# A change to a kernel

A Trainium2 kernel in raw Bass. Each change is traced through the code before it is run; then its result is given, and at the end why.

## The inputs

From the reference program:

~~~python
D_MODEL = 1024
BATCH = 1
SEQ = 256
DEPTH = 2
N_A_LAYERS = (DEPTH + 1) // 2
N_B_LAYERS = DEPTH // 2
N_DENSE = (DEPTH + 1) // 2
N_MOE = DEPTH // 2
MLA_HEADS = 8
QK_NOPE = 128
QK_ROPE = 64
V_HEAD = 128
Q_LORA = 384
KV_LORA = 256
ROPE_THETA = 10000.0
Q_BLOCK = 128
SWA_HEADS = 16
SWA_KV_HEADS = 2
SWA_HEAD_DIM = 64
WINDOW = 128
BLOCK = 128
REL_BUCKETS = 32
REL_MAX_DIST = 128
D_FF = 2816
N_EXPERTS = 8
TOP_K = 2
D_FF_EXPERT = 3584
EPS = 1e-6
NEG_INF = -1e30
kernel_name = "yoco_mla_swa_sink_t5_moe_trunk"
_drawn_inputs = setup_inputs
def setup_inputs(seed: int = 0) -> dict:
    key = jax.random.key(seed)
    ks = iter(jax.random.split(key, 40))
    f32 = jnp.float32
    def w(shape, fan_in):
        return jax.random.normal(next(ks), shape, f32) * (fan_in ** -0.5)
    def gain(shape):
        return 1.0 + 0.1 * jax.random.normal(next(ks), shape, f32)
    def small(shape, s=0.02):
        return s * jax.random.normal(next(ks), shape, f32)
    x = jax.random.normal(next(ks), (BATCH, SEQ, D_MODEL), f32)
    offset = jax.random.randint(next(ks), (BATCH, 1), 0, 1024, dtype=jnp.int32)
    positions = (offset + jnp.arange(SEQ, dtype=jnp.int32)[None, :]).astype(jnp.int32)
    kvw = SWA_KV_HEADS * SWA_HEAD_DIM
    return {
        "x": x,
        "positions": positions,
        "mla_w_in": w((N_A_LAYERS, D_MODEL, Q_LORA + KV_LORA + QK_ROPE), D_MODEL),
        "mla_g_q": gain((N_A_LAYERS, Q_LORA)),
        "mla_g_kv": gain((N_A_LAYERS, KV_LORA)),
        "mla_w_uq": w((N_A_LAYERS, Q_LORA, MLA_HEADS * (QK_NOPE + QK_ROPE)), Q_LORA),
        "mla_w_ukv": w((N_A_LAYERS, KV_LORA, MLA_HEADS * (QK_NOPE + V_HEAD)), KV_LORA),
        "mla_w_o": w((N_A_LAYERS, MLA_HEADS * V_HEAD, D_MODEL), MLA_HEADS * V_HEAD),
        "kv_g": gain((D_MODEL,)),
        "kv_w": w((D_MODEL, 2 * kvw), D_MODEL),
        "kv_b": small((2 * kvw,)),
        "swa_w_q": w((N_B_LAYERS, D_MODEL, SWA_HEADS * SWA_HEAD_DIM), D_MODEL),
        "swa_b_q": small((N_B_LAYERS, SWA_HEADS * SWA_HEAD_DIM)),
        "swa_sinks": small((N_B_LAYERS, SWA_HEADS), 0.5),
        "swa_w_o": w((N_B_LAYERS, SWA_HEADS * SWA_HEAD_DIM, D_MODEL), SWA_HEADS * SWA_HEAD_DIM),
        "swa_b_o": small((N_B_LAYERS, D_MODEL)),
        "rel_bias": small((REL_BUCKETS, SWA_HEADS), 0.5),
        "g_attn": gain((DEPTH, D_MODEL)),
        "g_ffn": gain((DEPTH, D_MODEL)),
        "ffn_w_gate": w((N_DENSE, D_MODEL, D_FF), D_MODEL),
        "ffn_w_up": w((N_DENSE, D_MODEL, D_FF), D_MODEL),
        "ffn_w_down": w((N_DENSE, D_FF, D_MODEL), D_FF),
        "moe_w_router": w((N_MOE, D_MODEL, N_EXPERTS), D_MODEL),
        "moe_w_gate": w((N_MOE, N_EXPERTS, D_MODEL, D_FF_EXPERT), D_MODEL),
        "moe_w_up": w((N_MOE, N_EXPERTS, D_MODEL, D_FF_EXPERT), D_MODEL),
        "moe_w_down": w((N_MOE, N_EXPERTS, D_FF_EXPERT, D_MODEL), D_FF_EXPERT),
        "g_final": gain((D_MODEL,)),
    }
def setup_inputs(seed=0):
    import zlib
    import numpy as np
    out = dict(_drawn_inputs(seed))
    spreads = {}
    factors = {'swa_b_q': 5.837, 'swa_sinks': 7.107}
    for name, (base, spread) in spreads.items():
        noise = np.random.default_rng([zlib.crc32(name.encode()), seed]).standard_normal(out[name].shape)
        drawn = base * np.exp(spread * noise) if base else spread * noise
        out[name] = __import__('jax').numpy.asarray(drawn.astype(out[name].dtype))
    for name, factor in factors.items():
        out[name] = (out[name] * factor).astype(out[name].dtype)
    return out
~~~

## The kernel

This version passes the check below. Parts that the changes do not touch are left out, as marked.

~~~python
from contextlib import ExitStack
import numpy as np
import concourse.bass as bass
from concourse import mybir
ALU = mybir.AluOpType
ACT = mybir.ActivationFunctionType
AX = mybir.AxisListType
F32 = mybir.dt.float32
F32R = mybir.dt.float32r
BF16 = mybir.dt.bfloat16
I32 = mybir.dt.int32
U32 = mybir.dt.uint32
P = 128
D = 1024
KD = D // P
S = 256
TT = S // P
# ... lines 18 to 23 left out
AH, KVH, HD = 16, 2, 64
G = AH // KVH
# ... lines 26 to 31 left out
NE, DFE = 8, 3584
# ... lines 33 to 36 left out
SLOTS = 96
NARROW = 64
REST = SLOTS - NARROW
SWEEPS = -(-S // SLOTS)
ITEMS_MAX = NE * SWEEPS
# ... lines 42 to 46 left out
FIRST_AT = 12
C_ID, C_TRI, C_ONE, C_MLA, C_WIN, C_IOTA = 0, 128, 256, 384, 768, 1024
C_E8 = C_IOTA + SLOTS
C_THR = C_E8 + NE
C_INV = C_THR + 1
# ... lines 52 to 58 stand in the diff
C2 = float(np.float32(np.round((TWO_PI - 6.28125) * 2 ** 20) / 2 ** 20))
C3 = float(np.float32(TWO_PI - 6.28125 - np.round((TWO_PI - 6.28125) * 2 ** 20) / 2 ** 20))
PI_LO = float(np.nextafter(np.float32(np.pi), np.float32(0)))
def constants():
    c = np.zeros((P, C_N), np.float32)
# ... lines 64 to 72 left out
    c[:, C_IOTA:C_IOTA + SLOTS] = np.arange(SLOTS)
    c[:, C_E8:C_E8 + NE] = np.arange(NE)
# ... lines 75 to 81 left out
class Semaphores:
    def __init__(self, sem):
# ... lines 84 to 86 left out
        self.smalls_loaded = sem("smalls_loaded")
# ... lines 88 to 104 left out
        self.rstd_ready = sem("rstd_ready")
        self.xn_ready = sem("xn_ready")
        self.xT_mm = sem("xT_mm")
        self.xT_ready = sem("xT_ready")
# ... lines 109 to 167 left out
        self.sp_ready = sem("sp_ready")
        self.spT_mm = sem("spT_mm")
        self.spT_ready = sem("spT_ready")
        self.spv_mm = sem("spv_mm")
# ... lines 172 to 177 stand in the diff
        self.gate_exp = sem("gate_exp")
        self.route_cum_mm = sem("route_cum_mm")
        self.counts_ready = sem("counts_ready")
        self.piece_landed = [sem("piece_landed%d" % n) for n in range(LAPS)]
        self.ahead_loaded = sem("ahead_loaded")
        self.gu_read = sem("gu_read")
        self.gu_mm = sem("gu_mm")
        self.sg_ready = sem("sg_ready")
        self.hh_ready = sem("hh_ready")
        self.tr_mm = sem("tr_mm")
        self.hhT_ready = sem("hhT_ready")
        self.down_mm = sem("down_mm")
        self.y_ready_a = sem("y_ready_a")
        self.y_ready_v = sem("y_ready_v")
# ... lines 192 to 197 stand in the diff
        self.sgt_mm = sem("sgt_mm")
        self.sgt_ready = sem("sgt_ready")
        self.scat_mm = sem("scat_mm")
        self.h_added = sem("h_added")
def build(nc, x, positions, w_in, g_q, g_kv, w_uq, w_ukv, w_o, kv_g, kv_w, kv_b, swa_w_q, swa_b_q,
          swa_sinks, swa_w_o, swa_b_o, rel_bias, g_attn, g_ffn, f_gate, f_up, f_down, w_router,
          e_gate, e_up, e_down, g_final, consts, out):
    with ExitStack() as ctx:
# ... lines 206 to 212 left out
        ps = ctx.enter_context(nc.psum_tensor("ps", [P, 8, 512], F32))
# ... lines 214 to 216 left out
        h = sb("h", [P, TT, D])
        xn = sb("xn", [P, TT, D])
        xT = sb("xT", [P, KD, S])
# ... lines 220 to 222 left out
        vecs = sb("vecs", [V_N, P])
        vecT = sb("vecT", [P, V_N])
        pos_i = sb("pos_i", [P, TT], I32)
        pos_f = sb("pos_f", [P, TT])
        stat = sb("stat", [P, 16])
        wr = sb("wr", [P, KD, NE])
# ... lines 229 to 233 left out
        order = sb("order", [P, NE], I32)
        place_of = sb("place_of", [P, 8, NE])
        place_of2 = sb("place_of2", [P, 8, NE])
# ... lines 237 to 240 left out
        ident = cst[:, C_ID:C_ID + P]
# ... lines 242 to 290 left out
        SWO_BANK = (5, 3, 0, 1)
        T_BANK = ((6, 7, 6), (0, 1, 2))
        GATHER_BANK, DOWN_BANK = 4, 6
# ... lines 294 to 298 left out
        grow = carve(D)
# ... lines 300 to 308 left out
        xgT = carve(KD * SLOTS, "p (k n) -> p k n", k=KD)
# ... lines 310 to 412 left out
        def down_row(r):
            c0 = (place(2 * LAPS) + D * r) % (LAPS * PIECE)
            return whole[:, c0:c0 + D]
        def down_pieces(r):
            return range(2 * LAPS + D * r // PIECE, 2 * LAPS + (D * r + D - 1) // PIECE + 1)
        def last_down_row(m):
            return (PIECE * (m + 1 - 2 * LAPS) - 1) // D
# ... lines 420 to 438 left out
        def _(sp):
            for t, landed in enumerate((s.x_loaded0, s.x_loaded1)):
                sp.dma_start(h[:, t, :], x[0, t * P:(t + 1) * P, :]).then_inc(landed, 16)
            loads = [
                (vecs[V_GA0:V_GA0 + 8, :], g_attn[0].rearrange("(k n) -> k n", n=P)),
                (vecs[V_GF0:V_GF0 + 8, :], g_ffn[0].rearrange("(k n) -> k n", n=P)),
                (vecs[V_GA1:V_GA1 + 8, :], g_attn[1].rearrange("(k n) -> k n", n=P)),
                (vecs[V_KVG:V_KVG + 8, :], kv_g.rearrange("(k n) -> k n", n=P)),
                (vecs[V_GQ:V_GQ + 3, :], g_q[0].rearrange("(k n) -> k n", n=P)),
                (vecs[V_GKV:V_GKV + 2, :], g_kv[0].rearrange("(k n) -> k n", n=P)),
# ... lines 449 to 454 stand in the diff
            for dst, src in loads:
                sp.dma_start(dst, src, allow_slow_non_contiguous=dst.dtype == I32).then_inc(s.smalls_loaded, 16)
            for n, (name, src, k, cols, _, _) in enumerate(stream):
                old = earlier_fill(n, slot_of[n])
                if old is not None:
                    sp.wait_ge(stream[old][4], stream[old][5])
                sp.dma_start(w_of(name), src).then_inc(slot_landed[slot_of[n]], 16)
# ... lines 462 to 466 left out
            def room_for(i, m, first):
                if m < LAPS:
                    if not first:
                        sp.wait_ge(s.down_mm, i * (2 * TILES) + (last_down_row(m + 2 * LAPS) + 2 - 2 * TILES))
# ... lines 471 to 480 left out
                if k < KD - 1:
                    sp.wait_ge(s.gu_read, i * (2 * KD - 2) + (half * (KD - 1) + k + 2))
                else:
                    sp.wait_ge(s.gu_mm, i * 8 + (4 * half + 5))
# ... lines 485 to 496 left out
            with sp.Fori(1, NE) as i:
                load_item(i, sp.value_load(order[0:1, bass.ds(i, 1)], min_val=0, max_val=NE - 1), False)
# ... lines 499 to 507 left out
        def _(pool):
# ... lines 509 to 518 left out
            def rstd(dst, src, n=1):
                done[0] += 1
                pool.wait_ge(s.ms_ready, done[0])
                nc.gpsimd.tensor_tensor(stat[:, dst:dst + n], stat[:, src:src + n], cst[:, C_MH:C_MH + n], ALU.pow).then_inc(s.rstd_ready, 1)
# ... lines 523 to 527 left out
            for dst, src in more:
                pool.dma_start(dst, src).then_inc(s.biasrows_loaded, 16)
# ... lines 530 to 540 left out
            pool.dma_start(bo_row, swa_b_o[0:1, :].to_broadcast([P, D])).then_inc(s.rel_loaded, 16)
            pool.dma_start(grow, g_ffn[1:2, :].to_broadcast([P, D])).then_inc(s.rel_loaded, 16)
            pool.wait_ge(s.rel_loaded, 16 * 10)
            pool.wait_ge(s.xn_ready, 6)
# ... lines 545 to 547 left out
            pool.wait_ge(s.swo_mm, 4)
            pool.dma_start(gfin, g_final.rearrange("(a n) -> a n", a=1).to_broadcast([P, D])).then_inc(s.rel_loaded, 16)
            pool.wait_ge(s.ahead_loaded, 32)
            pool.wait_ge(s.gu_read, 2)
# ... lines 552 to 555 left out
        def _(act):
            def squares(t):
                act.activation(xn[:, t, :], h[:, t, :], ACT.Square, accum_out=stat[:, t:t + 1]).then_inc(s.ssq_ready, 1)
# ... lines 559 to 563 left out
            act.copy(vecT[:], ps[:, 0, 0:V_N]).then_inc(s.vecT_ready, 1)
# ... lines 565 to 567 left out
            for t in range(TT):
                act.wait_ge(s.latq_mm, t + 1)
                act.activation(cq[:, t, :], ps[:, 4 + t, 0:QL], ACT.Square, accum_out=stat[:, t:t + 1]).then_inc(s.ssq_ready, 1)
            for t in range(TT):
                act.wait_ge(s.latkv_mm, t + 1)
                act.activation(ckv[:, t, :], ps[:, 6 + t, 0:KVL], ACT.Square, accum_out=stat[:, 6 + t:7 + t]).then_inc(s.ssq_ready, 1)
            for u in range(8):
                if u == 2:
# ... lines 576 to 579 left out
                    act.copy(krT, ps[:, 1, 0:S]).then_inc(s.krT_ready, 1)
                act.wait_ge(s.qk_mm, u + 1)
                dst = qT if u < 4 else kT
                act.copy(dst[:, 2 * (u % 4):2 * (u % 4) + 2, :], ps[:, QK_BANK[u], :].rearrange("p (k n) -> p k n", k=2)).then_inc(s.qk_ready, 1)
            for n in range(4):
                t, half = n // 2, n % 2
                act.wait_ge(s.ukv_v_mm, n + 1)
                act.copy(v_rows[:, t, half * 512:(half + 1) * 512], ps[:, n, :]).then_inc(s.v_ready, 1)
            for i in range(MH + 1):
# ... lines 589 to 595 left out
                if i >= 1:
# ... lines 597 to 599 left out
                    act.copy(pT[:, (i - 1) % 2, :], ps[:, 4 + (i - 1) % 2, 0:3 * P]).then_inc(s.pT_ready, 1)
            def w_hi_part(q):
# ... lines 602 to 605 left out
                act.copy(hi, w).then_inc(s.whi_ready, 1)
            w_hi_part(0)
            w_hi_part(1)
            for t in range(TT):
                act.wait_ge(s.h_attn0, 2 * t + 2)
                squares(t)
                for b in range(2):
                    act.wait_ge(s.xg_ready, 2 * t + b + 1)
                    act.copy(xT_hi[:, 4 * b:4 * b + 4, t * P:(t + 1) * P], x_gained(t, b)).then_inc(s.xhi_ready, 1)
            for q in range(2, NU + 2):
# ... lines 616 to 625 left out
                for c, t in rows_T_of(q - 2):
# ... lines 627 to 629 left out
                    act.copy(hidden_T_place(fhhT_hi, c, t), hidden_T_bank(c, t)).then_inc(s.fhhT_hi_ready, 1)
# ... lines 631 to 635 left out
            for t in range(TT):
                act.wait_ge(s.sv_mm, t + 1)
                act.copy(sv[:, t, :], ps[:, 7 if t == 0 else 5, 0:P]).then_inc(s.sv_ready, 1)
            def sq_evac(u):
                act.wait_ge(s.sq_mm, u + 1)
                for j in range(2):
                    g = 2 * u + j
                    act.activation(sqT[:, g, :], ps[:, Q_BANK[u], j * S:(j + 1) * S], ACT.Identity, bias=gcol(V_BQ, g)).then_inc(s.sq_ready, 1)
# ... lines 644 to 651 left out
            def spT_evac(i):
# ... lines 653 to 655 left out
                act.copy(spT[:, i % 2, :], ps[:, i % 2, 0:3 * P]).then_inc(s.spT_ready, 1)
            def swa_out(i):
# ... lines 658 to 660 left out
                act.copy(soT[part:part + 64, 4 * v + g // 2, :], ps[part:part + 64, 6 + i % 2, 0:S]).then_inc(s.soT_ready, 1)
# ... lines 662 to 683 left out
            for t in range(TT):
                act.wait_ge(s.h_attn1, 2 * t + 2)
                squares(t)
            act.wait_ge(s.gate_arg, 1)
            act.activation(rt[:, :, 49:50], rt[:, :, 48:49], ACT.Exp).then_inc(s.gate_exp, 1)
            def silu_part(i, n, narrow):
                c, a = n % 4, n % 2
                act.wait_ge(s.gu_mm, i * 8 + (n + 2))
                act.wait_ge(s.hh_ready, i * 8 + max(n - 1, 0) + 1)
                if narrow:
# ... lines 694 to 697 left out
                act.activation(sg[64:SLOTS, a, :], ps[SLOTS:P, c, 0:CH], ACT.Silu).then_inc(s.sg_ready, 1)
            def hhT_evac(i, half, n, narrow):
                act.wait_ge(s.tr_mm, i * 6 + (3 * half + n + 2))
                m = NARROW if narrow else SLOTS
                j0, j1 = GROUPS[n]
                src = ps[:, T_BANK[half][n], 0:(j1 - j0) * SLOTS].rearrange("p (j n) -> p j n", j=j1 - j0)
                act.copy(hhT[:, half, j0:j1, 0:m], src[:, :, 0:m]).then_inc(s.hhT_ready, 1)
            act.sem_inc(s.sg_ready, 1)
# ... lines 706 to 711 stand in the diff
            items = act.value_load(n_items[0:1, 0:1], min_val=NE, max_val=ITEMS_MAX)
            def act_item(i, narrow):
                act.wait_ge(s.sgt_mm, i + 2)
                act.copy(sgt[0:SLOTS].rearrange("p t n -> p (t n)"), ps[0:SLOTS, 7, 0:S]).then_inc(s.sgt_ready, 1)
                for half in range(2):
                    for c in range(4):
                        silu_part(i, 4 * half + c, narrow)
                    for n in range(3):
                        hhT_evac(i, half, n, narrow)
                act.wait_ge(s.gath_mm, i + 3)
                act.copy(xgT[:, 4:8, :].rearrange("p k n -> p (k n)"), ps[:, GATHER_BANK + 1, 0:4 * SLOTS]).then_inc(s.xgT_ready_a, 1)
                act.wait_ge(s.down_mm, i * (2 * TILES) + (2 * TILES + 1))
                if narrow:
                    act.copy(ysb[0:NARROW, 0:512], ps[0:NARROW, DOWN_BANK, :]).then_inc(s.y_ready_a, 1)
                    return
                act.copy(ysb[NARROW:SLOTS, 512:1024], ps[SLOTS:P, DOWN_BANK, :]).then_inc(s.act_chain, 1)
                act.copy(ysb[0:SLOTS, 0:512], ps[0:SLOTS, DOWN_BANK, :]).then_inc(s.y_ready_a, 1)
# ... lines 729 to 734 left out
            for t in range(TT):
                act.wait_ge(s.h_added, items * 4 + (2 * t + 3))
                act.activation(xT[:].rearrange("p k n -> p (k n)")[:, t * D:(t + 1) * D], h[:, t, :], ACT.Square,
                               accum_out=stat[:, t:t + 1]).then_inc(s.ssq_ready, 1)
            orow = out[0].rearrange("(t p) d -> t p d", p=P)
            for t in range(TT):
                act.wait_ge(s.xn_ready, 9 + t)
                act.dma_start(orow[t], xn[:, t, :]).then_inc(s.out_stored, 16)
        @block.tensor
        def _(pe):
            def rows_to_T(n, t, off):
                pe.wait_ge(s.xn_ready, 2 * n + t + 1)
                for k in range(KD):
# ... lines 748 to 754 stand in the diff
            rows_to_T(0, 1, 0)
            for name, bank, n, sem in (("win_q", 4, QL, s.latq_mm), ("win_kv", 6, KVL + ROPE, s.latkv_mm)):
                weights_here(pe, name)
                w = w_of(name)
                for t in range(TT):
                    pe.wait_ge(s.xT_ready, 2 * t + 2)
                    for k in range(KD):
                        mm = pe.matmul(ps[:, bank + t, 0:n], xT[:, k, t * P:(t + 1) * P], w[:, k, :],
# ... lines 763 to 765 left out
            for k in range(3):
                for t in range(TT):
                    mm = pe.transpose(ps[:, k // 2, (k % 2) * S + t * P:(k % 2) * S + (t + 1) * P],
                                      cq[:, t, k * P:(k + 1) * P], ident)
            mm.then_inc(s.cT_mm, 1)
            pe.wait_ge(s.cqT_ready, 3)
            for half in range(2):
                if half == 1:
                    pe.wait_ge(s.ckv_ready, 2)
                    for k in range(2):
                        for t in range(TT):
                            mm = pe.transpose(ps[:, 0, k * S + t * P:k * S + (t + 1) * P], ckv[:, t, k * P:(k + 1) * P], ident)
                    mm.then_inc(s.cT_mm, 1)
                    pe.wait_ge(s.krope_ready, 2)
                    for t in range(TT):
                        mm = pe.transpose(ps[:, 1, t * P:(t + 1) * P], kr[:, t, :], ident)
# ... lines 782 to 940 left out
            pe.wait_ge(s.xT_ready, 6)
            pe.wait_ge(s.whi_ready, 2)
            pe.wait_ge(s.wlo_ready, 2)
            for t in range(TT):
                if t == 1:
                    rows_to_T(1, 1, 4)
                    pe.wait_ge(s.xT_ready, 8)
# ... lines 948 to 962 left out
            for t in range(TT):
                if t == 1:
                    rows_to_T(2, 1, 0)
                pe.wait_ge(s.xT_ready, 10 + 4 * t)
# ... lines 967 to 973 left out
            pe.wait_ge(s.xT_ready, 16)
# ... lines 975 to 1001 left out
            def sprobs_T(i):
# ... lines 1003 to 1007 left out
                pe.transpose(ps[:, i % 2, 2 * P:3 * P], bias1[:, i, P:2 * P], ident).then_inc(s.spT_mm, 1)
# ... lines 1009 to 1027 left out
            def swo_product(n, tiles, first, last):
                t, half = n // 2, n % 2
                w = w_of("swo%d" % half)
                for k in tiles:
                    mm = pe.matmul(ps[:, SWO_BANK[n], :], soT[:, k, t * P:(t + 1) * P], w[:, k, :],
                                   start=(first and k == tiles[0]), stop=(last and k == tiles[-1]))
                if last:
                    mm.then_inc(s.swo_mm, 1)
# ... lines 1036 to 1051 left out
            swo_product(0, (0, 4, 1, 5), True, False)
# ... lines 1053 to 1055 left out
            pe.wait_ge(s.soT_ready, 12)
            swo_product(0, (2, 6), False, False)
            swo_product(1, (0, 4, 1, 5, 2, 6), True, False)
            quad_out(3, False)
            spv(AH - 1)
# ... lines 1061 to 1089 stand in the diff
                for j in range(3):
                    pe.matmul(ps[32 * j:32 * j + 32, bank, :], thirds[j], left, start=first, stop=last)
                pe.matmul(ps[SLOTS:P, bank, :], thirds[2], right, start=first, stop=last)
                for j, cols in ((0, 0), (1, 0), (0, LASTQ), (1, LASTQ)):
                    q = 32 * j + cols // 4
                    mm = pe.matmul(ps[q:q + 32, bank + 1, 0:LASTQ], thirds[j], right[:, cols:cols + LASTQ], start=first, stop=last)
                return mm
            def wide_products(i, half, k, lhs, wg, wu):
# ... lines 1098 to 1104 left out
                def ups_of(c):
                    for j in range(3):
                        pe.matmul(ps[32 * j:32 * j + 32, c, 0:CH], thirds[j], wu[:, c * CH:(c + 1) * CH], start=first, stop=last)
                    mm = pe.matmul(ps[SLOTS:P, c, 0:CH], thirds[2], wg[:, c * CH:(c + 1) * CH], start=first, stop=last)
                    if last:
                        mm.then_inc(s.gu_mm, 1)
                    return mm
                for c in (0, 2):
                    if first and half == 1:
                        pe.wait_ge(s.hh_ready, i * 8 + (c + 3))
# ... lines 1115 to 1118 left out
            def narrow_products(i, half, k, lhs, wg, wu):
                for c in range(4):
                    if k == 0 and half == 1:
                        pe.wait_ge(s.hh_ready, i * 8 + (c + 2))
# ... lines 1123 to 1125 left out
                    if k == KD - 1:
                        mm.then_inc(s.gu_mm, 1)
                return mm
            def products(i, half, k, narrow):
                mg, mu = ppos[("g", half, k)], ppos[("u", half, k)]
# ... lines 1131 to 1138 stand in the diff
                    mm = wide_products(i, half, k, xgT[:, k, :], piece(mg), piece(mu))
                if k < KD - 1:
                    mm.then_inc(s.gu_read, 1)
            def scatter(i, t):
                if t == 0:
                    pe.wait_ge(s.y_ready_a, i + 1)
                    pe.wait_ge(s.y_ready_v, i + 1)
                    pe.wait_ge(s.sgt_ready, i + 1)
                for half in range(2):
                    j = 2 * t + half
                    if t == 1:
                        pe.wait_ge(s.h_added, i * 4 + (half + 2))
                    pe.matmul(ps[:, SCATTER_BANK[j], :], sgt[0:SLOTS, t, :], ysb[0:SLOTS, half * 512:(half + 1) * 512],
                              start=True, stop=True).then_inc(s.scat_mm, 1)
            def scatter_T(i):
                pe.wait_ge(s.selg_ready, i * 2 + 3)
                pe.wait_ge(s.h_added, i * 4 + 5)
                pe.transpose(ps[0:SLOTS, 7, 0:P], selg[:, 0, :], ident)
                pe.transpose(ps[0:SLOTS, 7, P:2 * P], selg[:, 1, :], ident).then_inc(s.sgt_mm, 1)
            def hidden_T(i, half, n, narrow):
                if n == 0:
                    pe.wait_ge(s.hh_ready, i * 8 + (4 * half + 5))
# ... lines 1161 to 1165 left out
                for j in range(j0, j1):
                    m = NARROW if narrow and j > j0 else SLOTS
                    c0 = (j - j0) * SLOTS
                    mm = pe.transpose(ps[:, T_BANK[half][n], c0:c0 + m], hh[0:m, :].rearrange("m (p j) -> m j p", j=TILES)[:, j, :], ident[0:m, 0:m])
                mm.then_inc(s.tr_mm, 1)
            def down(i, half, j, narrow):
# ... lines 1172 to 1181 left out
                if narrow:
                    lhs = hhT[:, half, j, 0:NARROW]
                    pe.matmul(ps[0:NARROW, DOWN_BANK, :], lhs, w[:, 0:512], start=first, stop=last)
                    mm = pe.matmul(ps[64:64 + NARROW, DOWN_BANK + 1, :], lhs, w[:, 512:1024], start=first, stop=last)
# ... lines 1186 to 1192 stand in the diff
            pe.wait_ge(s.counts_ready, 1)
            items = pe.value_load(n_items[0:1, 0:1], min_val=NE, max_val=ITEMS_MAX)
            def pe_item(i, narrow):
                for k in range(KD):
                    products(i, 0, k, narrow)
# ... lines 1198 to 1203 left out
                for k in range(KD):
                    products(i, 1, k, narrow)
                    if k < 3:
                        hidden_T(i, 0, k, narrow)
                for j in range(TILES):
                    down(i, 0, j, narrow)
                    if j in (4, 9, 13):
                        hidden_T(i, 1, j // 5 if j < 13 else 2, narrow)
                pe.wait_ge(s.sel_ready, i * 2 + 5)
                gather()
                for j in range(TILES):
                    down(i, 1, j, narrow)
# ... lines 1216 to 1224 left out
        def _(dve):
            chain = [0]
            def link(ins):
                chain[0] += 1
                ins.then_inc(s.dve_chain, 1)
                dve.wait_ge(s.dve_chain, chain[0])
            squares, norms = [0], [0]
            def mean_squares(dst, src, width, n=1, tiles=1):
                squares[0] += tiles
                norms[0] += 1
                dve.wait_ge(s.ssq_ready, squares[0])
                dve.tensor_scalar(stat[:, dst:dst + n], stat[:, src:src + n], 1.0 / width, EPS, ALU.mult, ALU.add).then_inc(s.ms_ready, 1)
            def norm_rows(t, gain=None):
                mean_squares(2 + t, t, D)
                dve.wait_ge(s.rstd_ready, norms[0])
                if gain is None:
                    dve.tensor_scalar(xn[:, t, :], h[:, t, :], stat[:, 4 + t:5 + t], None, ALU.mult).then_inc(s.xn_ready, 1)
                else:
                    dve.scalar_tensor_tensor(out=xn[:, t, :], in0=h[:, t, :], scalar=stat[:, 4 + t:5 + t], in1=gain,
                                             op0=ALU.mult, op1=ALU.mult).then_inc(s.xn_ready, 1)
            def evac_xT(n, t, off, dst, gain):
                dve.wait_ge(s.xT_mm, 2 * n + t + 1)
                for b in range(2):
                    src = ps[:, off + 2 * t + b, :].rearrange("p (k n) -> p k n", k=4)
                    o = dst[:, 4 * b:4 * b + 4, t * P:(t + 1) * P]
                    if gain is None:
                        dve.tensor_copy(o, src).then_inc(s.xT_ready, 1)
                    else:
# ... lines 1253 to 1259 stand in the diff
            def reduced(dst, quarter):
                link(dve.tensor_scalar(ang[:, 1], ang[:, 0], float(1 / TWO_PI), quarter, ALU.mult, ALU.add))
                link(dve.tensor_scalar(ang[:, 1], ang[:, 1], MAGIC, MAGIC, ALU.add, ALU.subtract))
                link(dve.scalar_tensor_tensor(out=ang[:, 2], in0=ang[:, 1], scalar=-C1, in1=ang[:, 0], op0=ALU.mult, op1=ALU.add))
# ... lines 1264 to 1267 left out
            norm_rows(0)
            norm_rows(1)
            dve.wait_ge(s.vecT_ready, 1)
            evac_xT(0, 0, 0, xT, V_GA0)
            evac_xT(0, 1, 0, xT, V_GA0)
# ... lines 1273 to 1275 left out
            mean_squares(8, 0, QL, 2, 2)
            dve.wait_ge(s.rstd_ready, 3)
            for t in range(TT):
                dve.tensor_scalar(cq[:, t, :], ps[:, 4 + t, 0:QL], stat[:, 12 + t:13 + t], None, ALU.mult).then_inc(s.cq_ready, 1)
            mean_squares(10, 6, KVL, 2, 2)
# ... lines 1281 to 1283 left out
            dve.wait_ge(s.rstd_ready, 4)
            for t in range(TT):
                dve.tensor_scalar(ckv[:, t, :], ps[:, 6 + t, 0:KVL], stat[:, 14 + t:15 + t], None, ALU.mult).then_inc(s.ckv_ready, 1)
            dve.wait_ge(s.sincos_ready, 2)
            for t in range(TT):
# ... lines 1289 to 1296 left out
                link(dve.tensor_tensor(krv[:, 0, 0:HALF], a, b, ALU.subtract))
                link(dve.tensor_tensor(krv[:, 0, HALF:ROPE], c, d, ALU.add))
                dve.tensor_copy(krv[:, 1, :], krv[:, 0, :]).then_inc(s.krope_ready, 1)
            for t in range(TT):
# ... lines 1301 to 1304 left out
                cos = cosn[:, t:t + 1, 0:HALF].to_broadcast([P, MH, HALF])
                sin = cosn[:, t:t + 1, HALF:2 * HALF].to_broadcast([P, MH, HALF])
# ... lines 1307 to 1310 left out
                dve.tensor_tensor(o[:, :, 0:HALF], a, b, ALU.subtract).then_inc(s.qrope_ready, 1)
# ... lines 1312 to 1336 left out
            for i in range(MH + 3):
                if i < MH:
                    mla_max(i)
                if 1 <= i <= MH:
                    mla_norm(i - 1)
# ... lines 1342 to 1347 stand in the diff
            dve.wait_ge(s.rel_loaded, 16 * 8)
            by_h = [tabs_h[:, n, :].rearrange("p (k v g) -> p k v g", k=4, v=KVH) for n in range(2)]
            dve.tensor_tensor(tabs[:].rearrange("p (k g v) -> p k v g", k=4, v=KVH), by_h[0], by_h[1], ALU.subtract).then_inc(s.table_step, 1)
            for n in range(3):
                dve.wait_ge(s.table_step, 2 * n + 1)
                dve.tensor_copy(tab_parts[:, n, :], tabs[:]).then_inc(s.delta_ready, 1)
                if n < 2:
                    dve.wait_ge(s.delta_ready, n + 1)
                    dve.tensor_tensor(tabs[:], tabs[:], tab_parts[:, n, :], ALU.subtract).then_inc(s.table_step, 2)
            link(dve.tensor_copy(sinks[:].rearrange("p (g v) -> p v g", v=KVH), sinks_h[:].rearrange("p (v g) -> p v g", v=KVH)))
            def add_out(n, mm, done, bank=(0, 1, 2, 3)):
                t, half = n // 2, n % 2
                dve.wait_ge(mm, n + 1)
                hv = h[:, t, half * 512:(half + 1) * 512]
                dve.tensor_tensor(hv, hv, ps[:, bank[n], :], ALU.add).then_inc(done, 1)
            def w_lo_part(q):
# ... lines 1364 to 1368 left out
                dve.tensor_tensor(lo, w, hi.bitcast(F32), ALU.subtract).then_inc(s.wlo_ready, 1)
            def evac_xT_split(t):
                dve.wait_ge(s.xT_mm, 2 + t + 1)
                for b in range(2):
                    src = ps[:, 4 + 2 * t + b, :].rearrange("p (k n) -> p k n", k=4)
                    g = vecT[:, V_GF0 + 4 * b:V_GF0 + 4 * b + 4].unsqueeze(2).to_broadcast([P, 4, P])
                    dve.tensor_tensor(x_gained(t, b), src, g, ALU.mult).then_inc(s.xg_ready, 1)
                for b in range(2):
# ... lines 1377 to 1379 left out
                    dve.tensor_tensor(xT_lo[part], x_gained(t, b), xT_hi[part].bitcast(F32), ALU.subtract).then_inc(s.xT_ready, 1)
            w_lo_part(0)
            w_lo_part(1)
            add_out(0, s.wo_mm, s.h_attn0)
            add_out(1, s.wo_mm, s.h_attn0)
            norm_rows(0)
            add_out(2, s.wo_mm, s.h_attn0)
            evac_xT_split(0)
            add_out(3, s.wo_mm, s.h_attn0)
            norm_rows(1)
# ... lines 1390 to 1396 left out
            def bias_out(r):
                dve.wait_ge(s.bias_mm, r + 1)
                for dst, c0, nj, m, n in ((bias1, 0, 2, C_WIN, S), (bias0, 128, 1, C_WIN + P, P)):
                    src = ps[:, 7, c0:c0 + nj * 64].rearrange("p (j k h) -> p j k h", j=nj, k=4)
                    mask = cst[:, m:m + n].rearrange("p (k j) -> p j k", k=4)[:, nj * r:nj * r + nj, :]
                    o = dst.rearrange("p h (k j) -> p j k h", k=4)[:, nj * r:nj * r + nj]
                    dve.tensor_tensor(o, src, mask.unsqueeze(3).to_broadcast([P, nj, 4, AH]), ALU.add).then_inc(s.bias_ready, 1)
# ... lines 1404 to 1413 left out
            def hidden_T_lo(c, t):
                dve.wait_ge(s.fhhT_hi_ready, both_or(c, t))
                dve.tensor_tensor(hidden_T_place(fhhT_lo, c, t), hidden_T_bank(c, t),
                                  hidden_T_place(fhhT_hi, c, t).bitcast(F32), ALU.subtract).then_inc(s.fhhT_lo_ready, 1)
# ... lines 1418 to 1446 left out
            norm_rows(0)
            ffn_add(n0 + 2)
            ffn_add(n0 + 3)
            evac_xT(2, 0, 0, xT2, V_KVG)
            evac_xT(2, 0, 0, xT, V_GA1)
            norm_rows(1)
            evac_xT(2, 1, 0, xT2, V_KVG)
            evac_xT(2, 1, 0, xT, V_GA1)
            def swa_scores(q):
# ... lines 1456 to 1466 left out
                sk = sinks[:, c].unsqueeze(1).to_broadcast([P, 2, 4])
                link(dve.tensor_tensor(sstat[:, 5, :, c], sstat[:, 0, :, c], sk, ALU.max))
                link(dve.tensor_tensor(sstat[:, 2, :, c], sk, sstat[:, 5, :, c], ALU.subtract))
# ... lines 1470 to 1482 left out
            swa_norm(1)
            swa_scores(2)
            swa_scores(3)
            swa_norm(2)
# ... lines 1487 to 1505 stand in the diff
            dve.wait_ge(s.router_mm, 2)
            link(dve.tensor_copy(lg, ps[:, 2, 0:TT * NE].rearrange("p (t n) -> p t n", t=TT)))
            dve.max(top[:, 0, :], lg[:, 0, :])
            link(dve.max(top[:, 1, :], lg[:, 1, :]))
            dve.max_index(ridx[:, 0, :], top[:, 0, :], lg[:, 0, :])
            link(dve.max_index(ridx[:, 1, :], top[:, 1, :], lg[:, 1, :]))
            link(dve.tensor_copy(idx, ridx[:]))
# ... lines 1513 to 1529 stand in the diff
            link(dve.tensor_scalar(last_e[:, 1:2], last_e[:, 0:1], 0.0, NE - 1.0, ALU.is_equal, ALU.mult))
            link(dve.tensor_tensor(last_e[:, 0:1], last_e[:, 0:1], last_e[:, 1:2], ALU.add))
            dve.tensor_scalar(key, e_row, NE - 1.5, None, ALU.is_ge)
            link(dve.tensor_scalar(apart, e_row, last_e[:, 0:1], None, ALU.is_equal))
            link(dve.tensor_tensor(apart, apart, key, ALU.subtract))
            def in_order(v, n):
                both = apart.unsqueeze(1).to_broadcast([P, n, NE])
# ... lines 1537 to 1539 left out
                link(dve.tensor_tensor(part, both, total.to_broadcast([P, n, NE]), ALU.mult))
                link(dve.tensor_tensor(v, v, part, ALU.subtract))
            dve.tensor_copy(moved[:, 0:2, :], cum)
            dve.tensor_copy(moved[:, 2, :], counts)
            link(dve.tensor_copy(moved[:, 3, :], e_row))
            in_order(moved, 4)
            cum, counts = moved[:, 0:2, :], moved[:, 2, :]
            link(dve.tensor_copy(order[:], moved[:, 3, :]))
            for w in range(SWEEPS):
                link(dve.tensor_scalar(slots[:, :, w * NE:(w + 1) * NE], cum, -1.0 - w * SLOTS, None, ALU.add))
            top_count, more = rt[:, 0, 24:25], rt[:, 0, 25:25 + SWEEPS - 1]
            link(dve.tensor_reduce(top_count, counts, AX.X, ALU.max))
            for w in range(1, SWEEPS):
                link(dve.tensor_scalar(more[:, w - 1:w], top_count, w * SLOTS + 0.5, float(NE), ALU.is_ge, ALU.mult))
            link(dve.tensor_reduce(rt[:, 0, 28:29], more, AX.X, ALU.add))
            link(dve.tensor_scalar(n_items[:, 0:1], rt[:, 0, 28:29], float(NE), None, ALU.add))
            for w in range(SWEEPS):
                wide_w = dve.tensor_scalar(wide[:, w * NE:(w + 1) * NE], counts, w * SLOTS + NARROW + 0.5, None, ALU.is_ge)
                if w < SWEEPS - 1:
# ... lines 1559 to 1566 stand in the diff
            link(dve.tensor_tensor(z[:, :, 4:5], z[:, :, 1:2], z[:, :, 3:4], ALU.mult))
            link(dve.tensor_tensor(g1, o1, z[:, :, 3:4].to_broadcast([P, TT, NE]), ALU.mult))
            link(dve.tensor_tensor(o2, o2, z[:, :, 4:5].to_broadcast([P, TT, NE]), ALU.mult))
            link(dve.tensor_tensor(g1, g1, o2, ALU.add))
            in_order(g1, TT)
            for w in range(SWEEPS):
                link(dve.tensor_copy(gates[:, :, w * NE:(w + 1) * NE], g1))
            iota = cst[:, C_IOTA:C_IOTA + SLOTS]
            items = dve.value_load(n_items[0:1, 0:1], min_val=NE, max_val=ITEMS_MAX)
            def add_rows(i, j):
                t, half = j // 2, j % 2
                dve.wait_ge(s.scat_mm, i * 4 + (j + 2))
                hv = h[:, t, half * 512:(half + 1) * 512]
                dve.tensor_tensor(hv, hv, ps[:, SCATTER_BANK[j], :], ALU.add).then_inc(s.h_added, 1)
            def dve_item(i, narrow):
                for j in range(4):
                    add_rows(i, j)
                dve.wait_ge(s.sgt_mm, i + 1)
                for t in range(TT):
                    dve.tensor_scalar(selg[:, t, :], iota, slots[:, t, bass.ds(i, 1)], gates[:, t, bass.ds(i, 1)], ALU.is_equal, ALU.mult).then_inc(s.selg_ready, 1)
                dve.wait_ge(s.gath_mm, i + 2)
                for t in range(TT):
                    dve.tensor_scalar(sel[:, t, :], iota, slots[:, t, bass.ds(i + 1, 1)], None, ALU.is_equal).then_inc(s.sel_ready, 1)
                for n in range(8):
                    half, c, a = n // 4, n % 4, n % 2
                    m = NARROW if narrow else SLOTS
# ... lines 1593 to 1599 stand in the diff
                    dve.tensor_copy(ysb[0:NARROW, 512:1024], ps[64:64 + NARROW, DOWN_BANK + 1, :]).then_inc(s.y_ready_v, 1)
                else:
                    dve.tensor_copy(ysb[0:NARROW, 512:768], ps[0:NARROW, DOWN_BANK + 1, 0:LASTQ]).then_inc(s.y_last, 1)
                    dve.tensor_copy(ysb[0:NARROW, 768:1024], ps[64:64 + NARROW, DOWN_BANK + 1, 0:LASTQ]).then_inc(s.y_ready_v, 1)
# ... lines 1604 to 1612 left out
            for t in range(TT):
                norm_rows(t, gfin)
_INS = ["x", "positions", "mla_w_in", "mla_g_q", "mla_g_kv", "mla_w_uq", "mla_w_ukv", "mla_w_o", "kv_g", "kv_w", "kv_b",
        "swa_w_q", "swa_b_q", "swa_sinks", "swa_w_o", "swa_b_o", "rel_bias", "g_attn", "g_ffn", "ffn_w_gate", "ffn_w_up",
        "ffn_w_down", "moe_w_router", "moe_w_gate", "moe_w_up", "moe_w_down", "g_final"]
def kernel(**inputs):
# ... lines 1619 to 1628 left out
    args.append(nc.dram_tensor("out_0", (1, S, D), F32, kind="ExternalOutput").ap())
# ... lines 1630 to 1632 left out
~~~

## The check

Each version is built for the chip and then run in the instruction-level simulator with its race detector on. The run must end, and the outputs must be finite and agree with the reference within bounds. A version can fail by a data race, a semaphore race, a deadlock, NaN or inf, wrong values, a read of memory that it has not written, or a refusal by the build. The simulator fills memory that was never written with NaN and refuses most reads of bytes that still belong to an earlier tile.

## Change 1, to the kernel above

~~~diff
--- before.py
+++ after.py
@@ -52,7 +52,8 @@
 C_MH = C_INV + HALF
 C_N = C_MH + TT
 V_GA0, V_GF0, V_GA1, V_KVG, V_GQ, V_GKV, V_KVB, V_BQ = 0, 8, 16, 24, 32, 35, 37, 38
-V_N = V_BQ + G
+V_GF1 = V_BQ + G
+V_N = V_GF1 + KD
 MAGIC = 1.5 * 2.0 ** 23
 TWO_PI = 2 * np.pi
 C1 = float(np.float32(6.28125))
@@ -172,6 +173,8 @@
         self.soT_ready = sem("soT_ready")
         self.swo_mm = sem("swo_mm")
         self.h_attn1 = sem("h_attn1")
+        self.hT_mm = sem("hT_mm")
+        self.hT_ready = sem("hT_ready")
         self.router_mm = sem("router_mm")
         self.route_mask = sem("route_mask")
         self.gate_arg = sem("gate_arg")
@@ -192,6 +195,7 @@
         self.y_last = sem("y_last")
         self.sel_ready = sem("sel_ready")
         self.gath_mm = sem("gath_mm")
+        self.gath_first = sem("gath_first")
         self.xgT_ready_a = sem("xgT_ready_a")
         self.xgT_ready_v = sem("xgT_ready_v")
         self.selg_ready = sem("selg_ready")
@@ -449,6 +453,7 @@
                 (vecs[V_KVB:V_KVB + 1, :], kv_b[0:P].rearrange("(k n) -> k n", n=P)),
                 (vecs[V_BQ:V_BQ + G, 0:HD], swa_b_q[0, 0:512].rearrange("(k n) -> k n", n=HD)),
                 (vecs[V_BQ:V_BQ + G, HD:P], swa_b_q[0, 512:1024].rearrange("(k n) -> k n", n=HD)),
+                (vecs[V_GF1:V_GF1 + 8, :], g_ffn[1].rearrange("(k n) -> k n", n=P)),
                 (pos_i[:], positions[0].rearrange("(t p) -> p t", p=P)),
             ]
             sp.dma_start(cst[:], consts).then_inc(s.consts_loaded, 16)
@@ -706,6 +711,8 @@
             act.sem_inc(s.hhT_ready, 1)
             act.sem_inc(s.y_ready_a, 1)
             act.sem_inc(s.sgt_ready, 1)
+            act.wait_ge(s.gath_first, 2)
+            act.copy(xgT[:, 0:4, :].rearrange("p k n -> p (k n)"), ps[:, GATHER_BANK, 0:4 * SLOTS]).then_inc(s.xgT_ready_v, 1)
             act.wait_ge(s.gath_mm, 2)
             act.copy(xgT[:, 4:8, :].rearrange("p k n -> p (k n)"), ps[:, GATHER_BANK + 1, 0:4 * SLOTS]).then_inc(s.xgT_ready_a, 2)
             act.wait_ge(s.counts_ready, 1)
@@ -748,7 +755,7 @@
                     mm = pe.transpose(ps[:, off + 2 * t + k // 4, (k % 4) * P:(k % 4 + 1) * P], xn[:, t, k * P:(k + 1) * P], ident)
                 mm.then_inc(s.xT_mm, 1)
             pe.wait_ge(s.consts_loaded, 16)
-            pe.wait_ge(s.smalls_loaded, 160)
+            pe.wait_ge(s.smalls_loaded, 176)
             pe.transpose(ps[:, 0, 0:V_N], vecs[:], ident[0:V_N, 0:V_N]).then_inc(s.vecT_mm, 1)
             pe.wait_ge(s.vecT_ready, 1)
             rows_to_T(0, 0, 0)
@@ -1061,29 +1068,44 @@
             pe.wait_ge(s.soT_ready, AH)
             swo_product(0, (3, 7), False, True)
             swo_product(1, (3, 7), False, True)
+            def h_to_T(t, half):
+                pe.wait_ge(s.h_attn1, 2 * t + half + 1)
+                for j in range(4):
+                    k = 4 * half + j
+                    mm = pe.transpose(ps[:, 4 + 2 * t + half, j * P:(j + 1) * P], h[:, t, k * P:(k + 1) * P], ident)
+                mm.then_inc(s.hT_mm, 1)
+            def router(t, half):
+                pe.wait_ge(s.hT_ready, 2 * t + half + 1)
+                for k in range(4 * half, 4 * half + 4):
+                    mm = pe.matmul(ps[:, 2, t * NE:(t + 1) * NE], xT[:, k, t * P:(t + 1) * P], wr[:, k, :], start=(k == 0), stop=(k == KD - 1))
+                if half == 1:
+                    mm.then_inc(s.router_mm, 1)
             swo_product(2, range(KD), True, True)
-            rows_to_T(3, 0, 4)
-            swo_product(3, range(KD), True, True)
-            for t in range(TT):
-                if t == 1:
-                    rows_to_T(3, 1, 4)
-                pe.wait_ge(s.xT_ready, 18 + 2 * t)
-                for k in range(KD):
-                    mm = pe.matmul(ps[:, 2, t * NE:(t + 1) * NE], xT[:, k, t * P:(t + 1) * P], wr[:, k, :], start=(k == 0), stop=(k == KD - 1))
-                mm.then_inc(s.router_mm, 1)
+            h_to_T(0, 0)
+            h_to_T(0, 1)
+            swo_product(3, range(4), True, False)
+            h_to_T(1, 0)
+            swo_product(3, range(4, KD), False, True)
+            router(0, 0)
+            router(0, 1)
+            router(1, 0)
+            h_to_T(1, 1)
+            router(1, 1)
             pe.wait_ge(s.route_mask, 1)
             tri, ones = cst[:, C_TRI:C_TRI + P], cst[:, C_ONE:C_ONE + P]
             m0, m1 = rt[:, 0, 8:16], rt[:, 1, 8:16]
             pe.matmul(ps[:, 1, 0:8], tri, m0, start=True, stop=True)
             pe.matmul(ps[:, 1, 8:16], ones, m0, start=True, stop=False)
-            pe.matmul(ps[:, 1, 8:16], tri, m1, start=False, stop=True)
-            pe.matmul(ps[:, 1, 16:24], ones, m0, start=True, stop=False)
-            pe.matmul(ps[:, 1, 16:24], ones, m1, start=False, stop=True).then_inc(s.route_cum_mm, 1)
+            pe.matmul(ps[:, 1, 8:16], tri, m1, start=False, stop=True).then_inc(s.route_cum_mm, 1)
+            pe.matmul(ps[:, 3, 0:8], ones, m0, start=True, stop=False)
+            pe.matmul(ps[:, 3, 0:8], ones, m1, start=False, stop=True).then_inc(s.route_cum_mm, 1)
             def gather():
                 for k in range(KD):
                     for t in range(TT):
                         mm = pe.matmul(ps[:, GATHER_BANK + k // 4, (k % 4) * SLOTS:(k % 4 + 1) * SLOTS], xn[:, t, k * P:(k + 1) * P], sel[:, t, :],
                                        start=(t == 0), stop=(t == TT - 1))
+                    if k == 3:
+                        mm.then_inc(s.gath_first, 1)
                 mm.then_inc(s.gath_mm, 1)
             def wide_step(bank, slots, left, right, first, last):
                 thirds = [slots[:, 32 * j:32 * j + 32] for j in range(3)]
@@ -1131,8 +1153,9 @@
                 piece_here(pe, i, mg)
                 piece_here(pe, i, mu)
                 if half == 0 and k == 0:
+                    pe.wait_ge(s.xgT_ready_v, i + 2)
+                if half == 0 and k == 4:
                     pe.wait_ge(s.xgT_ready_a, i + 2)
-                    pe.wait_ge(s.xgT_ready_v, i + 2)
                 if narrow:
                     mm = narrow_products(i, half, k, xgT[:, k, 0:NARROW], piece(mg), piece(mu))
                 else:
@@ -1186,7 +1209,7 @@
                 else:
                     mm = wide_step(DOWN_BANK, hhT[:, half, j, :], w[:, 0:512], w[:, 512:1024], first, last)
                 mm.then_inc(s.down_mm, 1)
-            for q in (s.gu_mm, s.gu_read, s.tr_mm, s.down_mm, s.gath_mm, s.sgt_mm, s.scat_mm):
+            for q in (s.gu_mm, s.gu_read, s.tr_mm, s.down_mm, s.gath_mm, s.gath_first, s.sgt_mm, s.scat_mm):
                 pe.sem_inc(q, 1)
             pe.wait_ge(s.sel_ready, 3)
             gather()
@@ -1253,7 +1276,7 @@
                         g = vecT[:, gain + 4 * b:gain + 4 * b + 4].unsqueeze(2).to_broadcast([P, 4, P])
                         dve.tensor_tensor(o, src, g, ALU.mult).then_inc(s.xT_ready, 1)
             dve.wait_ge(s.consts_loaded, 16)
-            dve.wait_ge(s.smalls_loaded, 160)
+            dve.wait_ge(s.smalls_loaded, 176)
             link(dve.tensor_copy(pos_f[:], pos_i[:]))
             for t in range(TT):
                 link(dve.tensor_scalar(ang[:, 0, t, :], cst[:, C_INV:C_INV + HALF], pos_f[:, t:t + 1], None, ALU.mult))
@@ -1342,6 +1365,7 @@
                 if i >= 3:
                     mla_out(i - 3)
             dve.wait_ge(s.biasrows_loaded, 16 * 12)
+            link(dve.tensor_tensor(wr[:], wr[:], vecT[:, V_GF1:V_GF1 + KD].unsqueeze(2).to_broadcast([P, KD, NE]), ALU.mult))
             link(dve.tensor_copy(posq[:], posq_i[:]))
             link(dve.tensor_copy(posk[:], posk_i[:]))
             link(dve.tensor_scalar(posk[:], posk[:], cst[:, C_THR:C_THR + 1], None, ALU.add))
@@ -1487,19 +1511,27 @@
             swa_norm(3)
             dve.wait_ge(s.bo_added, 2)
             dve.wait_ge(s.rel_loaded, 16 * 10)
+            def evac_hT(t, half):
+                dve.wait_ge(s.hT_mm, 2 * t + half + 1)
+                src = ps[:, 4 + 2 * t + half, :].rearrange("p (k n) -> p k n", k=4)
+                dve.tensor_copy(xT[:, 4 * half:4 * half + 4, t * P:(t + 1) * P], src).then_inc(s.hT_ready, 1)
             add_out(0, s.swo_mm, s.h_attn1, SWO_BANK)
             add_out(1, s.swo_mm, s.h_attn1, SWO_BANK)
             norm_rows(0, grow)
             add_out(2, s.swo_mm, s.h_attn1, SWO_BANK)
-            evac_xT(3, 0, 4, xT, None)
-            add_out(3, s.swo_mm, s.h_attn1, SWO_BANK)
-            norm_rows(1, grow)
+            evac_hT(0, 0)
+            evac_hT(0, 1)
+            evac_hT(1, 0)
             dve.memset(ysb[:], 0.0).then_inc(s.y_last, 1)
             dve.memset(sgt[:], 0.0).then_inc(s.y_last, 1)
             dve.memset(hh[:], 0.0).then_inc(s.y_last, 1)
             dve.memset(slots[:, :, ITEMS_MAX:ITEMS_MAX + 1], -1.0).then_inc(s.y_last, 1)
             dve.memset(gates[:, :, ITEMS_MAX:ITEMS_MAX + 1], 0.0).then_inc(s.y_last, 1)
-            evac_xT(3, 1, 4, xT, None)
+            for q in (s.sel_ready, s.selg_ready, s.hh_ready, s.y_ready_v, s.xgT_ready_v, s.h_added):
+                dve.sem_inc(q, 1)
+            add_out(3, s.swo_mm, s.h_attn1, SWO_BANK)
+            evac_hT(1, 1)
+            mean_squares(3, 1, D)
             lg, mask, top, idx = (rt[:, :, 8 * n:8 * n + 8] for n in range(4))
             o1, o2, z, g1 = (rt[:, :, 8 * n:8 * n + 8] for n in range(4, 8))
             e8 = cst[:, C_E8:C_E8 + NE].unsqueeze(1).to_broadcast([P, TT, NE])
@@ -1513,17 +1545,20 @@
             dve.tensor_tensor(o1, e8, idx[:, :, 0:1].to_broadcast([P, TT, NE]), ALU.is_equal)
             link(dve.tensor_tensor(o2, e8, idx[:, :, 1:2].to_broadcast([P, TT, NE]), ALU.is_equal))
             dve.tensor_tensor(mask, o1, o2, ALU.add).then_inc(s.route_mask, 1)
-            dve.tensor_tensor(z[:, :, 0:1], top[:, :, 1:2], top[:, :, 0:1], ALU.subtract).then_inc(s.gate_arg, 1)
+            link(dve.tensor_tensor(z[:, :, 0:1], top[:, :, 1:2], top[:, :, 0:1], ALU.subtract))
+            dve.wait_ge(s.rstd_ready, norms[0])
+            dve.scalar_tensor_tensor(out=xn[:, 1, :], in0=h[:, 1, :], scalar=stat[:, 5:6], in1=grow,
+                                     op0=ALU.mult, op1=ALU.mult).then_inc(s.xn_ready, 1)
+            dve.tensor_tensor(z[:, :, 0:1], z[:, :, 0:1], stat[:, 4:6].unsqueeze(2), ALU.mult).then_inc(s.gate_arg, 1)
             dve.wait_ge(s.route_cum_mm, 1)
             cum = rt[:, :, 64:72]
             link(dve.scalar_tensor_tensor(out=cum, in0=ps[:, 1, 0:TT * NE].rearrange("p (t n) -> p t n", t=TT), scalar=1.0, in1=mask,
                                           op0=ALU.add, op1=ALU.mult))
-            for q in (s.sel_ready, s.selg_ready, s.hh_ready, s.y_ready_v, s.xgT_ready_v, s.h_added):
-                dve.sem_inc(q, 1)
             for t in range(TT):
                 dve.tensor_scalar(sel[:, t, :], cst[:, C_IOTA:C_IOTA + SLOTS], 1.0, cum[:, t, 0:1], ALU.add, ALU.is_equal).then_inc(s.sel_ready, 1)
+            dve.wait_ge(s.route_cum_mm, 2)
             e_row = cst[:, C_E8:C_E8 + NE]
-            counts = ps[:, 1, 16:24]
+            counts = ps[:, 3, 0:8]
             key, last_e, apart, moved = place_of[:, 0, :], place_of[:, 1, 0:2], place_of[:, 2, :], place_of[:, 4:8, :]
             link(dve.scalar_tensor_tensor(out=key, in0=counts, scalar=NARROW + 0.5, in1=e_row, op0=ALU.is_lt, op1=ALU.mult))
             link(dve.tensor_reduce(last_e[:, 0:1], key, AX.X, ALU.max))
@@ -1559,8 +1594,6 @@
                     link(wide_w)
             wide_w.then_inc(s.counts_ready, 1)
             dve.wait_ge(s.counts_ready, 1)
-            dve.wait_ge(s.gath_mm, 2)
-            dve.tensor_copy(xgT[:, 0:4, :].rearrange("p k n -> p (k n)"), ps[:, GATHER_BANK, 0:4 * SLOTS]).then_inc(s.xgT_ready_v, 1)
             dve.wait_ge(s.gate_exp, 1)
             link(dve.tensor_scalar(z[:, :, 2:3], z[:, :, 1:2], 1.0, None, ALU.add))
             link(dve.reciprocal(z[:, :, 3:4], z[:, :, 2:3]))
@@ -1593,7 +1626,7 @@
                     dve.wait_ge(s.sg_ready, i * 16 + (2 * n + 3))
                     dve.wait_ge(s.tr_mm, i * 6 + (3 * half + 1))
                     dve.tensor_tensor(hh[0:m, c * CH:(c + 1) * CH], sg[0:m, a, :], ps[0:m, c, 0:CH], ALU.mult).then_inc(s.hh_ready, 1)
-                dve.wait_ge(s.gath_mm, i + 3)
+                dve.wait_ge(s.gath_first, i + 3)
                 dve.tensor_copy(xgT[:, 0:4, :].rearrange("p k n -> p (k n)"), ps[:, GATHER_BANK, 0:4 * SLOTS]).then_inc(s.xgT_ready_v, 1)
                 dve.wait_ge(s.down_mm, i * (2 * TILES) + (2 * TILES + 1))
                 if narrow:
~~~

### Trace

1. Inventory in diff order.
   - `V_GF1`, `V_N` go from 46 to 54.
   - New semaphores `hT_mm`, `hT_ready`, `gath_first`.
   - One more `smalls_loaded` DMA fills vecs rows 46..53.
   - ACT takes over the first copy of `xgT[:, 0:4]` from bank 4.
   - PE waits 176.
   - PE transposes raw `h` (banks 4..7) instead of normalised `xn`, and `router` is split by halves in bank 2. The total count moves to bank 3 with a second `route_cum_mm`. `gather` signals after k=3.
   - `products` waits for `xgT_ready_a` only at k=4.
   - DVE scales `wr` by the gain and copies hT into xT. Memsets and `sem_inc`s move earlier, the second norm moves past the top-k, and the gate argument is multiplied by rstd.
   - DVE in the item waits on `gath_first`.

2. Vector table. The loads are GA0, GF0, GA1, KVG, GQ, GKV, KVB, two for BQ, and positions: 10, or 160. With GF1 there are 11, or 176, and both printed waits say 176. The transpose writes `ps[:, 0, 0:54]` with a 54x54 identity, and `act.copy(vecT[:], ps[:, 0, 0:V_N])` covers all columns. Growth is 32 bytes per partition.

3. Algebra. Before: logits = sum(h * rstd * g * wr). Now wr holds g * wr and the logits lack rstd. rstd is positive per row, so `max` and `max_index` choose the same experts. The gate difference is `z * stat[:, 4:6]`. Shapes are [P,2,1] on both sides. stat 4 comes from the first norm and stat 5 from `mean_squares(3, 1, D)`, followed by `dve.wait_ge(s.rstd_ready, norms[0])`. The subtraction is linked before the in-place multiply, so ACT's Exp receives the right argument.

4. Is `wr` loaded when DVE multiplies it? The line follows `biasrows_loaded` 16 * 12. The DMA that fills `wr` is in left-out lines, so this cannot be confirmed. The `vecT` side is closed by `dve.wait_ge(s.vecT_ready, 1)`. PE reads `wr` only after `hT_ready`, which DVE raises later.

5. PSUM in the new transposes. SWO_BANK is (5, 3, 0, 1).
   - `h_to_T(0,0)` writes bank 4 after h_attn1 >= 1. ACT's earlier reads are behind `soT_ready` AH.
   - `h_to_T(0,1)` writes bank 5, which add_out(0) reads. It waits h_attn1 >= 2, so that read is done.
   - `h_to_T(1,0)` and `(1,1)` write banks 6 and 7. ACT's reads of `6 + i % 2` are closed by `soT_ready` AH.
   - Product 3 stays open in bank 1 across the bank 6 transposes. A start flag clears only its own bank, and the second half has start=False, so the sum survives.
   - Bank 2: t=0 finishes before t=1's k=0 clears bits. The data stay.

6. Cycle check. PE after product 2 waits h_attn1 1 and 2; DVE gives both from swo_mm 1 and 2. PE then waits h_attn1 3. DVE first needs norm_rows(0), so ACT squares(0) at h_attn1 2 and Pool's rstd. Pool's `swo_mm` 4 wait could block this, but in the earlier code PE needed xn_ready 7 before product 3, so that rstd already precedes it. add_out(2) has swo_mm 3. DVE then drains hT_mm 1, 2, 3. PE finishes product 3 with no wait, and router(0,0), (0,1), (1,0) need hT_ready 1..3. h_to_T(1,1) needs h_attn1 4 from add_out(3), on swo_mm 4. DVE reads hT_mm 4 and router(1,1) follows with hT_ready 4. router_mm reaches 2. No cycle.

7. xn row 1. ACT `squares(1)` writes it as scratch, and DVE waits `ssq_ready` in mean_squares before rewriting it. PE no longer waits `xn_ready` 8. `gather` waits sel_ready 3 = one sem_inc plus two `sel` writes, which DVE executes after the xn write, with linked instructions between. VectorE is strict FIFO by the Trainium skill's PSUM page, so xn is complete. xn_ready still totals 8, and the final waits 9 + t hold.

8. Route counts. Bank 1 takes the cumulative sums after `route_mask`, hence after add_out(3). Bank 3 was read by add_out(1). After route_cum_mm 1, DVE reads bank 1 while PE writes bank 3: no collision. `counts` is read after 2. PE reuses banks 0..3 in items only after `counts_ready`, when counts has been copied to `moved`.

9. `xgT_ready_v` now has increments from DVE (1) and ACT (1). PE's first wait is 2 and needs both. The DVE copy of item 0 needs gath_first 3, which PE gives after that wait, so no other increment can stand in. gath_first: sem_inc 1, prologue 2, item 0 gives 3, item 3 gives 6 = i + 3, last likewise. Bank 4 is copied while the gather writes bank 5. In the item, the half-1 matmuls precede the gather in PE order, so overwriting `xgT[:, 0:4]` is safe. The `sel` rewrite still waits gath_mm i + 2.

10. Does moving the `xgT_ready_a` wait to k=4 expose bank 5? It would if `scatter(0, 0)` ran before k=4 and used bank 5, because its waits at i=0 are met by ACT's and DVE's `sem_inc`s. SCATTER_BANK and the call places are left out. The printed code gives a hint: `scatter_T`, writing bank 7, waits h_added i * 4 + 5, all four row adds, which is needed if the scatters use bank 7. The `y_ready` waits free banks 6 and 7. j=2 and j=3 wait for adds 0 and 1, so two banks alternate. That fits 6 and 7, not 5.

11. Moved memsets. `ysb`, `sgt`, `hh` are now cleared after hT_mm 3, when product 3's tiles 4..7 may still read `soT` and the swo weights. Formerly swo_mm 4 was behind them. Whether any of the three overlays `soT` or those weights is in left-out lines. Pool's gfin load waits swo_mm 4, so some overlay of that kind is possible. No printed line shows an overlap with the memset targets. The `sem_inc`s moved earlier still precede every later increment of those semaphores by DVE. `h_added` and `y_ready_v` are consumed only after `counts_ready`.

12. Removed `xT_ready` and `xT_mm` increments of the fourth norm: the only printed waits on 18 and 20 are removed too. xT is rewritten by evac_hT after PE's earlier readers, which precede hT_mm in PE order.

13. Weighing. No certain fault appears in the printed lines. The riskiest new access is the early memsets beside product 3, open only through unseen placement; next is the wait for bank 5, which the `scatter_T` wait makes harmless. The riskiest fully printed access, the gather's read of `xn[:, 1, :]`, is closed by `pe.wait_ge(s.sel_ready, 3)`. The forecast is a pass, with a data race as the main alternative.

Verdict before the run: it passes the check (chance of passing: 75 in 100).

### Result

The version failed with a data race.

~~~text
PsumBankConflict: PSUM bank conflict (core 0): PE WRITE(ps) and the earlier Activation READ(ps) both use PSUM bank 5, partitions 0-31, and nothing orders them: the earlier instruction is Activation instruction #213 and engine PE is only synchronized with Activation instructions through #212.
Prior Instruction I-1763 : ACT TensorCopy wait:S[gath_mm]>=R[Activation_tmp_1760] out=[dt.float32@arena_set+1024:[[12288, 128], [1, 384]]] in=[dt.float32@ps_set+2560:[[4096, 128], [1, 384]]]  update:S[xgT_ready_a]++1
Current Instruction I-4438 :  PE Matmult out=[dt.float32@ps_set+2560:[[4096, 32], [1, 448]]] in=[dt.float32@ring_set+22400:[[28672, 128], [1, 448]], dt.float32@arena_set+640:[[12288, 128], [1, 32]]] start_tensor_calc=True stop_tensor_calc=False tile_size=(128, 32) tile_position=(0, 0) 
~~~

## Trying a fix

A PE matmul with start set writes 448 columns of bank 5 while an ACT copy of 384 columns still reads it. The copy's register wait on gath_mm and its update xgT_ready_a by 1 name the copy from GATHER_BANK + 1 in act_item. The 32 stationary columns and CH = 448 point to wide_products of the following item; its bank 5 line is left out, so likely a gate accumulator at k = 0. Before, products waited for xgT_ready_a at k = 0; the change put that wait at k = 4, after four steps of writes. Step 10 weighed only scatter. The wait protects the bank as well as xgT[:, 4:8], so it must precede the first product that writes that bank. The bank 4 copy already has its wait at k = 0.

~~~diff
--- before.py
+++ after.py
@@ -1155,5 +1155,4 @@
                 if half == 0 and k == 0:
                     pe.wait_ge(s.xgT_ready_v, i + 2)
-                if half == 0 and k == 4:
                     pe.wait_ge(s.xgT_ready_a, i + 2)
                 if narrow:
~~~

Both copies, of banks 4 and 5, are now complete before any product of the item, narrow or wide. The counts stay: ACT raises xgT_ready_a by 2 in the prologue and by 1 per item. No cycle arises, since the previous gather, already issued by PE, is all that ACT's copy needs beyond its earlier work. The split gather, gath_first and the folded gain remain. A later hidden race or a value error is the remaining risk. Chance of passing: 88 in 100.

The patched version passed the check.

The run confirms that the wait on `xgT_ready_a` at k=0 closes the race; the patched version was not run on a chip. That the write is a gate accumulator in `wide_products` rests on a left-out line, as the try said, and `CH = 448` is inferred, not printed. That the step is k=0 follows from the message: the copy writes `xgT[:, 4:8]` at arena+1024, and the matmul's stationary operand starts 4 * 96 = 384 columns below that, at arena+640, which is `xgT[:, 0, :]`. The patch takes back the change's delay to k=4 for all items. Narrow items, whose products likely stay in banks 0 to 3, probably get more order than needed. The split gather stays.

## Why change 1 failed

The rule, from the message and the Trainium skill's PSUM page: two engines on one bank and quadrant must be ordered. Before the change, the k=0 wait released the bank as well as the data.

A chip does not order the two accesses itself. The PSUM page gives `PSUM_COLLISION` and wrong reads on overlap, and a late ACT copy would read products. Overlap in time was not run.

The trace in hindsight. Step 10 asked the right question, what is exposed in bank 5, but tested only `scatter`. Step 13 then called the bank 5 wait harmless because of `scatter_T`, whose wait comes in `pe_item` only after the k=0 product has been issued.

The printed code pointed to the wide path. `ups_of` fills rows 0 to 95 of bank c with ups and the last 32 with the third slot group's gates, so the other two groups' gates need another bank. In half 1, `hidden_T(i, 0, k, narrow)` takes 6 and 7 through `T_BANK[0]`, and `ups_of` takes 0 to 3. That leaves 4 and 5, the gather banks. Dropping a k=0 wait on bank 5 therefore needed proof for `wide_products`.

Step 8 holds: it concerned the count banks 1 and 3 and made no claim about banks 4 and 5. Step 11's doubt about the early memsets is unchanged in the patched version, where the check raised nothing.

To carry over. When a wait is moved later because its data are needed later, also list every other access that it orders, such as reads of PSUM banks, and check every conflicting access between the old and new places on each path, here wide and narrow. The wait may move past an access that does not conflict or that another wait orders.
